# A change to a kernel

A Trainium2 kernel in raw Bass. Each change is traced through the code before it is run; then its result is given, and at the end why.

## The inputs

From the reference program:

~~~python
D_MODEL = 1024
BATCH = 1
SEQ = 2048
DEPTH = 1
ATTN_HEADS = 8
ATTN_KV_HEADS = 2
ATTN_HEAD_DIM = 64
ATTN_GROUP = ATTN_HEADS // ATTN_KV_HEADS
WINDOW = 128
ATTN_BLOCK = 128
ROT_DIM = ATTN_HEAD_DIM // 4
ROPE_THETA = 500000.0
ATTN_Q_WIDTH = ATTN_HEADS * ATTN_HEAD_DIM
ATTN_KV_WIDTH = ATTN_KV_HEADS * ATTN_HEAD_DIM
DN_HEADS = 4
DN_KEY_DIM = 128
DN_VAL_DIM = 128
DN_CONV = 4
DN_CHUNK = 64
DN_K_WIDTH = DN_HEADS * DN_KEY_DIM
DN_V_WIDTH = DN_HEADS * DN_VAL_DIM
DN_CONV_DIM = 2 * DN_K_WIDTH + DN_V_WIDTH
MIX_WIDTH = ATTN_Q_WIDTH + DN_V_WIDTH
FFN_HIDDEN = ((-(-8 * D_MODEL // 3) + 255) // 256) * 256
NORM_EPS = 1e-6
IN_SPLIT_SIZES = (ATTN_Q_WIDTH, ATTN_KV_WIDTH, ATTN_KV_WIDTH, DN_CONV_DIM,
                  DN_HEADS, DN_HEADS, DN_V_WIDTH, D_MODEL, D_MODEL)
IN_WIDTH = sum(IN_SPLIT_SIZES)
kernel_name = "hybrid_swa_sink_gdn_swiglu_adaln"
F32 = jnp.float32
_drawn_inputs = setup_inputs
def setup_inputs(seed: int = 0) -> dict:
    key = jax.random.key(seed)
    ks = jax.random.split(key, 24)
    D = D_MODEL
    def nrm(k, shape, fan_in):
        return jax.random.normal(k, shape, F32) * (fan_in ** -0.5)
    def gain(k, shape):
        return 1.0 + 0.02 * jax.random.normal(k, shape, F32)
    x = jax.random.normal(ks[0], (BATCH, SEQ, D), F32)
    c = jax.random.normal(ks[1], (BATCH, D), F32)
    offset = jax.random.randint(ks[2], (BATCH, 1), 0, 4096, dtype=jnp.int32)
    positions = offset + jnp.arange(SEQ, dtype=jnp.int32)[None, :]
    dt = jnp.exp(jax.random.uniform(ks[13], (DEPTH, DN_HEADS), F32,
                                    jnp.log(0.001), jnp.log(0.1)))
    return {
        "x": x,
        "c": c,
        "positions": positions,
        "ada_w": nrm(ks[3], (DEPTH, D, 6 * D), D),
        "ada_b": 0.01 * jax.random.normal(ks[4], (DEPTH, 6 * D), F32),
        "norm1_g": gain(ks[5], (DEPTH, D)),
        "w_in": nrm(ks[6], (DEPTH, D, IN_WIDTH), D),
        "conv_w": nrm(ks[7], (DEPTH, DN_CONV, 1, DN_CONV_DIM), DN_CONV),
        "q_norm_g": gain(ks[8], (DEPTH, ATTN_HEAD_DIM)),
        "k_norm_g": gain(ks[9], (DEPTH, ATTN_HEAD_DIM)),
        "sinks": 0.5 * jax.random.normal(ks[10], (DEPTH, ATTN_HEADS), F32),
        "a_log": jnp.log(jax.random.uniform(ks[11], (DEPTH, DN_HEADS), F32, 1.0, 16.0)),
        "dt_bias": dt + jnp.log(-jnp.expm1(-dt)),
        "dn_norm_g": gain(ks[12], (DEPTH, DN_VAL_DIM)),
        "w_branch": nrm(ks[14], (DEPTH, MIX_WIDTH, D), ATTN_Q_WIDTH),
        "w_out": nrm(ks[15], (DEPTH, D, D), D),
        "norm2_g": gain(ks[16], (DEPTH, D)),
        "w_gate_up": nrm(ks[17], (DEPTH, D, 2 * FFN_HIDDEN), D),
        "w_down": nrm(ks[18], (DEPTH, FFN_HIDDEN, D), FFN_HIDDEN),
    }
def setup_inputs(seed=0):
    import zlib
    import numpy as np
    out = dict(_drawn_inputs(seed))
    spreads = {}
    factors = {'ada_b': 3.852,
     'norm1_g': 6.297,
     'q_norm_g': 36.043,
     'k_norm_g': 33.046,
     'sinks': 200.0,
     'dn_norm_g': 22.564,
     'norm2_g': 15.323}
    for name, (base, spread) in spreads.items():
        noise = np.random.default_rng([zlib.crc32(name.encode()), seed]).standard_normal(out[name].shape)
        drawn = base * np.exp(spread * noise) if base else spread * noise
        out[name] = __import__('jax').numpy.asarray(drawn.astype(out[name].dtype))
    for name, factor in factors.items():
        out[name] = (out[name] * factor).astype(out[name].dtype)
    return out
~~~

## The kernel

This version passes the check below. Parts that the changes do not touch are left out, as marked.

~~~python
import concourse.bass as bass
from concourse import mybir
import numpy as np
P = 128
D = 1024
SEQ = 2048
HEADS, KV_HEADS, HEAD_DIM = 8, 2, 64
GROUP = HEADS // KV_HEADS
ROT = HEAD_DIM // 4
THETA = 500000.0
DN_HEADS, DN_DIM, TAPS = 4, 128, 4
FFN = 2816
EPS = 1e-6
KD = D // P
BLK = 512
NB = SEQ // BLK
NT = BLK // P
QKW = (HEADS + KV_HEADS) * HEAD_DIM
ATW = QKW + KV_HEADS * HEAD_DIM
DNT = 3 * DN_HEADS
NFT = FFN // P
FFN_GROUPS = ((0, 8), (8, 8), (16, 6))
# ... lines 23 to 29 left out
U_DN = 0
U_BA = U_DN + DNT
U_AT = U_BA + 1
U_Z = U_AT + 2 * (ATW // 256)
U_GATE = U_Z + 4
U_BRANCH = U_GATE + 2 * KD
U_OUT = U_BRANCH + KD
U_FFN = U_OUT + 8
U_PER = U_FFN + 2 * NFT + 8 * len(FFN_GROUPS)
RING = 3
assert U_PER % RING == 0 and U_PER == 123
UW = 1024
J_DN = 0
# ... lines 43 to 47 left out
J_OUT = J_BRANCH + 2 * KD
J_FFN = J_OUT + 8
J_PER = J_FFN + 2 * NFT + 8 * len(FFN_GROUPS)
# ... lines 51 to 58 left out
def evacuators():
    who = ["A"] * J_BRANCH + ["V"] * (J_FFN - J_BRANCH)
    for _, count in FFN_GROUPS:
        who += ["A", "V"] * count + ["V"] * 8
# ... lines 63 to 74 stand in the diff
    kinds += ["two banks"] * KD + ["token"] * 4
# ... lines 76 to 87 left out
    def __init__(self, sem, per, before=0):
        self.sem, self.per, self.before = sem, per, before
    def at(self, b, n):
        return b * self.per + (self.before + n)
def layer_program(nc, x, cond, pos, ada_w, ada_bc, ada_br, g1, g2, qkg, sinks, a_log, dt_bias, conv_w,
                  dn_g, wstream, out):
    fp32, fp32r, i8, i32 = mybir.dt.float32, mybir.dt.float32r, mybir.dt.int8, mybir.dt.int32
# ... lines 95 to 98 left out
    def at(name, shape, dt, offset):
        t = nc.alloc_sbuf_tensor_at(name, shape, dt, offset=offset)
        return t, offset + -(-int(np.prod(shape[1:])) * size[dt] // 32) * 32
    def sb(name, shape, dt=fp32):
        t, top[0] = at(name, shape, dt, top[0])
        return t
    w_raw = [sb(f"w_raw{s}", [P, UW]) for s in range(RING)]
    w_hi = [sb(f"w_hi{s}", [P, UW], fp32r) for s in range(RING)]
    w_lo = [sb(f"w_lo{s}", [P, UW], fp32r) for s in range(RING)]
    zone1 = top[0]
    h_hi, o = at("h_hi", [P, KD, BLK], fp32r, zone1)
    h_lo, top[0] = at("h_lo", [P, KD, BLK], fp32r, o)
# ... lines 111 to 114 left out
    h2_hi, o = at("h2_hi", [P, KD, BLK], fp32r, zone2)
    h2_lo, o = at("h2_lo", [P, KD, BLK], fp32r, o)
    ada_buf = [at(f"ada_buf{k}", [P, KD, 512], fp32, zone2 + k * KD * 512 * 4)[0] for k in range(2)]
# ... lines 118 to 121 left out
    kdup, o = at("kdup", [P, KV_HEADS, 2, HEAD_DIM], fp32, o)
# ... lines 123 to 135 stand in the diff
    HW = [P, DN_HEADS, P]
    t_q, o = at("t_q", HW, fp32, zone5)
# ... lines 138 to 168 left out
    xs, o = at("xs", [P, 2, D], fp32, zone5)
    nf, o = at("nf", [P, 2, D], fp32, o)
# ... lines 171 to 190 left out
    ones = sb("ones", [P, P])
# ... lines 192 to 194 left out
    gains = sb("gains", [P, 2, HEAD_DIM])
    cosb = sb("cosb", [P, SEQ // P, ROT // 2])
    sinb = sb("sinb", [P, SEQ // P, ROT // 2])
    taps = sb("taps", [P, DNT, TAPS])
    mod_a = sb("mod_a", [P, 2, KD])
    mod_b = sb("mod_b", [P, 2, KD])
    nrm_g = sb("nrm_g", [P, 2, KD])
    cbias = sb("cbias", [P, 6, KD])
    dng = sb("dng", [P, 1])
# ... lines 204 to 209 left out
    cs = sb("cs", [P, KD])
    dtb = sb("dtb", [P, DN_HEADS])
    nea = sb("nea", [P, DN_HEADS])
    al = sb("al", [P, DN_HEADS])
    snk = sb("snk", [P, HEADS])
# ... lines 215 to 221 left out
    d_rq, d_qs = sb("d_rq", [P, DN_HEADS]), sb("d_qs", [P, DN_HEADS])
# ... lines 223 to 229 stand in the diff
    ang_r, o = at("ang_r", [P, NPOS, ROT // 2], fp32, o)
    gb = nc.alloc_psum_tensor("gb", [P, 4 * 512], fp32)
    mb = nc.alloc_psum_tensor("mb", [P, 4 * 512], fp32)
    def bank(j):
        return gb[:, (j % 4) * 512:(j % 4) * 512 + 512]
    def pair(j):
# ... lines 236 to 241 stand in the diff
        return ap.rearrange("p (a b) n -> p b a n", b=2)
# ... lines 243 to 248 left out
    def sig(name, per, before=0):
        return Signal(nc.alloc_semaphore(name), per, before)
    w_loaded = [sig(f"w_loaded{s}", 16 * U_PER // RING) for s in range(RING)]
    w_high = sig("w_high", U_PER)
    w_ready = sig("w_ready", U_PER, RING)
    full = sig("full", J_PER, J_PER)
    half_done = sig("half_done", HALVES, HALVES)
    a_evac = sig("a_evac", A_PER, A_PER)
    v_evac = sig("v_evac", V_PER, V_PER)
    conv_done = sig("conv_done", DNT)
# ... lines 259 to 265 stand in the diff
    x1_done = sig("x1_done", 4)
    stored = sig("stored", 64, 64)
# ... lines 268 to 271 left out
        sig(s, NT) for s in ("at_squared", "at_ssq", "at_rstd", "qk_ready", "qk_turned", "qT_ready")]
# ... lines 273 to 277 left out
        sig(s, NT) for s in ("tok_turned", "d_sq", "d_ssq", "d_rstd", "kn_ready", "kdec_ready", "kn_turned",
                             "knT_ready", "clipped", "decays")]
    gram, na_ready, na_turned, nT_ready = [
        sig(s, NT) for s in ("gram", "na_ready", "na_turned", "nT_ready")]
# ... lines 282 to 288 left out
    o_sq, o_ssq, o_rstd, o_ready, o_turned, dn_saved = [
        sig(s, NT) for s in ("o_sq", "o_ssq", "o_rstd", "o_ready", "o_turned", "dn_saved")]
# ... lines 291 to 303 stand in the diff
    places = ffn_places()
    x_t = x.rearrange("(b t p) d -> b p t d", t=NT, p=P)
    out_t = out.rearrange("(b t p) d -> b p t d", t=NT, p=P)
    with nc.Block() as block:
        @block.sync
# ... lines 309 to 360 stand in the diff
            pool.memset(tri[:, :], 1.0)
# ... lines 362 to 396 left out
            pool.drain().then_inc(pool_set, 1)
# ... lines 398 to 405 stand in the diff
                    power(d_rs[:, :], d_ss[:, :], 2 * DN_HEADS, d_ssq, d_ssq.at(b, t + 1), d_rstd)
# ... lines 407 to 412 left out
                for i in range(NT + 1):
# ... lines 414 to 440 stand in the diff
            def norm_squares(n, src):
                act.activation(n_scr[:, :], src, ACT.Square, accum_out=n_ss[:, n % 2:n % 2 + 1]).then_inc(n_sq.sem, 1)
            def norm_high(n, value, hi):
                act.wait_ge(n_full.sem, value)
                t = n % NT
                act.activation(hi[:, :, t * P:t * P + P], nf[:, n % 2, :].rearrange("p (k n) -> p k n", k=KD), ACT.Copy
                               ).then_inc(n_high.sem, 1)
            def store_columns(b, c):
                part = slice(c * 256, c * 256 + 256)
                act.wait_ge(x1_done.sem, x1_done.at(b, c + 1))
                act.dma_start(out_t[b, :, :, part], x1[:, :, part]).then_inc(stored.sem, 16)
            act.wait_ge(pool_set, 1)
            for t in range(NT):
                act.wait_ge(xs_loaded[t % 2].sem, 16 * (t // 2 + 1))
# ... lines 455 to 465 stand in the diff
                        split(b, U_DN + c + 2)
                        if c == 0:
                            act.wait_ge(stored.sem, stored.at(b, 0))
                        act.wait_ge(full.sem, full.at(b, J_DN + c + 1))
                        act.activation(qkv[:, c, HALO:], bank(J_DN + c), ACT.Copy).then_inc(a_evac.sem, 1)
# ... lines 471 to 474 left out
                act.wait_ge(full.sem, full.at(b, J_BA + 2))
# ... lines 476 to 596 left out
                for gi, (u0, j0, f0, count) in enumerate(places):
                    for f in range(count + 1):
                        if f < count:
                            split(b, u0 + 2 * f + 2)
                            split(b, u0 + 2 * f + 3)
                            act.wait_ge(full.sem, full.at(b, j0 + 2 * f + 1))
                            act.activation(hs[f % 2][:, :], bank(j0 + 2 * f), ACT.Silu).then_inc(a_evac.sem, 1)
                        if f:
                            if f == 1 and gi:
                                act.wait_ge(full.sem, full.at(b, j0))
# ... lines 607 to 616 stand in the diff
                        split(b, u0 + 2 * count + c + 2)
                        if gi == 2 and c in (3, 5, 7):
# ... lines 619 to 621 left out
        def _(dve):
# ... lines 623 to 634 left out
            for quarter, dst in ((0.0, ang_r), (0.25, ang)):
# ... lines 636 to 641 left out
                src = ang
                for part in (T1, T2, T3):
                    dve.scalar_tensor_tensor(dst[:, :, :], turn[:, :, :], -part, src[:, :, :], ALU.mult, ALU.add)
                    dve.drain()
                    src = dst
                if quarter:
                    dve.tensor_scalar(dst[:, :, :], dst[:, :, :], float(np.pi / 2), None, ALU.add)
                    dve.drain()
# ... lines 650 to 685 stand in the diff
                    else:
                        dve.drain()
                        last = dve.scalar_tensor_tensor(total, buf[:, k, :], cs[:, k:k + 1], total, ALU.mult, ALU.add)
# ... lines 689 to 694 stand in the diff
            def norm_mean(n, value):
                dve.wait_ge(n_sq.sem, value)
                dve.tensor_scalar(n_ss[:, n % 2:n % 2 + 1], n_ss[:, n % 2:n % 2 + 1], 1.0 / D, EPS, ALU.mult, ALU.add
                                  ).then_inc(n_ms.sem, 1)
            def norm_rows(n, value, src, dst):
                dve.wait_ge(n_pow.sem, value)
                dve.tensor_scalar(dst, src, n_rs[:, n % 2:n % 2 + 1], None, ALU.mult).then_inc(n_xn.sem, 1)
            def norm_modulate(n, value, which):
                dve.wait_ge(n_turn.sem, value)
                ps = mb[:, (n % 2) * 1024:(n % 2) * 1024 + 1024].rearrange("p (k n) -> p k n", k=KD)
                f = nf[:, n % 2, :].rearrange("p (k n) -> p k n", k=KD)
                dve.tensor_tensor(f, ps, mod_a[:, which, :].unsqueeze(2).to_broadcast([P, KD, P]), ALU.mult)
                dve.drain()
                dve.tensor_tensor(f, f, mod_b[:, which, :].unsqueeze(2).to_broadcast([P, KD, P]), ALU.add
                                  ).then_inc(n_full.sem, 1)
            def norm_low(n, value, hi, lo):
                dve.wait_ge(n_high.sem, value)
                t = n % NT
                dve.tensor_tensor(lo[:, :, t * P:t * P + P], nf[:, n % 2, :].rearrange("p (k n) -> p k n", k=KD),
                                  hi[:, :, t * P:t * P + P].bitcast(fp32), ALU.subtract).then_inc(n_ready.sem, 1)
# ... lines 715 to 755 stand in the diff
            def prepare(b, t, step):
                heads = lambda a: a.rearrange("p (h d) -> p h d", d=HEAD_DIM)
# ... lines 758 to 788 left out
            for b in range(NB):
                for c in range(DNT):
# ... lines 791 to 795 left out
                    dve.wait_ge(a_evac.sem, a_evac.at(b, J_DN + c + 1))
# ... lines 797 to 799 left out
                    dve.tensor_scalar(a, qkv[:, c, 0:BLK], taps[:, c, 0:1], None, ALU.mult)
                    for k in range(1, TAPS):
# ... lines 802 to 807 stand in the diff
                dve.wait_ge(ba_turned.sem, ba_turned.at(b, 1))
                dve.tensor_tensor(g_a[:, :, :], ba[:, :, 4:8], dtb[:, :].unsqueeze(1).to_broadcast(TH), ALU.add
# ... lines 810 to 830 left out
                dve.tensor_tensor(g_c[:, :, :], g_c[:, :, :], g_a[:, :, :], ALU.add)
# ... lines 832 to 839 stand in the diff
                dve.tensor_tensor(g_nbe[:, :, :], g_nb[:, :, :], g_egc[:, :, :], ALU.mult).then_inc(g_nbe_ready.sem, 1)
                for u in range(U_Z, U_GATE):
                    split(b, u + 2)
# ... lines 843 to 848 stand in the diff
                        wait_alone(dve, own_copied, own_copied.at(b, 2 * t + g + 1))
# ... lines 850 to 969 left out
                def add_columns(j, c, row, done=None):
                    part = slice(c * 256, c * 256 + 256)
# ... lines 972 to 985 left out
                for i in range(NT + 2):
# ... lines 987 to 998 stand in the diff
                for gi, (u0, j0, f0, count) in enumerate(places):
                    for f in range(count + 1):
                        if f < count:
# ... lines 1002 to 1004 left out
                            dve.wait_ge(full.sem, full.at(b, j0 + 2 * f + 2))
# ... lines 1006 to 1008 left out
                        if f:
# ... lines 1010 to 1021 stand in the diff
                        split(b, u0 + 2 * count + 2 * c + 2)
                        split(b, u0 + 2 * count + 2 * c + 3)
                        add_columns(j0 + 2 * count + 2 * c, c, 1, x1_done if gi == 2 else None)
        @block.tensor
# ... lines 1026 to 1044 stand in the diff
                pe.wait_ge(n_xn.sem, value)
                for k in range(KD):
# ... lines 1047 to 1060 stand in the diff
                s, per = (a_evac, A_PER) if who == "A" else (v_evac, V_PER)
                n = WHO[:k + 1].count(who) if k >= 0 else WHO[:k % J_PER + 1].count(who) - per
                pe.wait_ge(s.sem, s.at(b, n))
            def by_feature(b, u, j, hi, lo, kk=range(KD), first=0, count=None):
                s, n = u % RING, 3 * len(kk)
                count = n if count is None else count
                if first == 0:
                    pe.wait_ge(w_ready.sem, w_ready.at(b, u + 1))
                    free_bank(b, j)
                for i in range(first, first + count):
                    k, part = kk[i // 3], i % 3
# ... lines 1072 to 1097 left out
            for b in range(NB):
                def token_chunk(u, j, hi, lo, kn=4, ready=None):
                    for half in range(2):
                        if ready is not None:
                            ready(half)
                        last = by_token(b, u + half, j, half, hi, lo, kn)
# ... lines 1104 to 1129 stand in the diff
                    left = [0]
# ... lines 1131 to 1262 left out
                def branch(i, side):
# ... lines 1264 to 1276 left out
                    if side:
                        last.then_inc(full.sem, 2)
# ... lines 1279 to 1284 left out
                    branch(i, 1)
# ... lines 1286 to 1319 stand in the diff
                    for c in range(4):
# ... lines 1321 to 1324 left out
def kernel(x, c, positions, ada_w, ada_b, norm1_g, w_in, conv_w, q_norm_g, k_norm_g, sinks, a_log, dt_bias,
# ... lines 1326 to 1333 left out
    def token(w, r0, kn, n0):
        part = w[r0:r0 + kn * P, n0:n0 + 256].reshape(kn, P, 256).transpose(1, 0, 2).reshape(P, kn * 256)
# ... lines 1336 to 1372 left out
    for name, a in ins.items():
        a = arr(a)
        arrays[f"in_{name}"] = a
        args.append(nc.dram_tensor(f"in_{name}", a.shape, mybir.dt.from_np(a.dtype), kind="ExternalInput").ap())
    args.append(nc.dram_tensor("out_0", (SEQ, D), mybir.dt.float32, kind="ExternalOutput").ap())
# ... lines 1378 to 1380 left out
~~~

## The check

Each version is built for the chip and then run in the instruction-level simulator with its race detector on. The run must end, and the outputs must be finite and agree with the reference within bounds. A version can fail by a data race, a semaphore race, a deadlock, NaN or inf, wrong values, a read of memory that it has not written, or a refusal by the build. The simulator fills memory that was never written with NaN and refuses most reads of bytes that still belong to an earlier tile.

## Change 1, to the kernel above

~~~diff
--- before.py
+++ after.py
@@ -63,12 +63,10 @@
     return who
 WHO = evacuators()
 A_PER, V_PER = WHO.count("A"), WHO.count("V")
-ADA_ORDER = (0, 1, 2, 3, 4, 6, 5, 7, 10, 8, 11, 9)
-ADA_BUFFERS = 3
+ADA_FIRST, ADA_TURNS = 4, 12
 def is_gate(chunk):
     return chunk // 2 in (2, 5)
-def sums_through(turn):
-    return sum(not is_gate(c) for c in ADA_ORDER[:turn + 1])
+ADA_ISSUE = {0: (4, 5), 8: (6,), 11: (7,), 14: (8,), 17: (9,), 20: (10,), 22: (11,)}
 def last_uses():
     found, j, halves = [], 0, 0
     kinds = ["bank"] * DNT + ["two banks"] + ["token"] * 5 + ["bank"] * (2 * KD)
@@ -123,13 +121,13 @@
     hid_hi, o = at("hid_hi", [P, 8, BLK], fp32r, zone3)
     hid_lo, top[0] = at("hid_lo", [P, 8, BLK], fp32r, o)
     ada_sum, o = at("ada_sum", [P, 2, 512], fp32, zone3)
-    bias_row, o = at("bias_row", [P, 2, D], fp32, o)
+    bias_row, place_pos = at("bias_row", [P, 2, D], fp32, o)
     zone4 = top[0]
     qkv, o = at("qkv", [P, DNT, HALO + BLK], fp32, zone4)
     oT_hi, o = at("oT_hi", [P, 8, BLK], fp32r, zone4)
     oT_lo, top[0] = at("oT_lo", [P, 8, BLK], fp32r, o)
     x1, o = at("x1", [P, NT, D], fp32, zone4)
-    ada_buf.append(at("ada_buf2", [P, KD, 512], fp32, zone4)[0])
+    ada_buf += [at(f"ada_buf{2 + k}", [P, KD, 512], fp32, zone4 + k * KD * 512 * 4)[0] for k in range(2)]
     z_act = sb("z_act", [P, NT, DN_HEADS * DN_DIM])
     gate_row = sb("gate_row", [P, 2, D])
     zone5 = top[0]
@@ -223,7 +221,7 @@
     o_ss, o_rs = sb("o_ss", [P, DN_HEADS]), sb("o_rs", [P, DN_HEADS])
     n_ss, n_rs = sb("n_ss", [P, 2]), sb("n_rs", [P, 2])
     NPOS = SEQ // P
-    pos_i, o = at("pos_i", [P, NPOS], i32, zone5)
+    pos_i, o = at("pos_i", [P, NPOS], i32, place_pos)
     pos_f, o = at("pos_f", [P, NPOS], fp32, o)
     ang, o = at("ang", [P, NPOS, ROT // 2], fp32, o)
     turn, o = at("turn", [P, NPOS, ROT // 2], fp32, o)
@@ -236,6 +234,10 @@
         return gb[:, (j % 4) * 512:(j % 4) * 512 + 1024].rearrange("p (t n) -> p t n", t=NT)
     def m(i, heads=4):
         return mb[:, i * 512:i * 512 + heads * P].rearrange("p (h n) -> p h n", h=heads)
+    def first_columns(turn):
+        return gb[:, 1536 + 4 * turn:1536 + 4 * turn + 4]
+    def ada_bank(turn):
+        return mb[:, (2 + turn % 2) * 512:(2 + turn % 2) * 512 + 512]
     def halves(g, old):
         return mb[:, g * 1024:g * 1024 + 1024].rearrange("p (b w n) -> p b w n", b=2, w=4)[:, :, 2 * old:2 * old + 2, :]
     def by_parity(ap):
@@ -259,7 +261,7 @@
     silu_done = sig("silu_done", DNT, 2)
     n_sq, n_ms, n_pow, n_xn, n_turn, n_full, n_high, n_ready = [
         sig(f"n_{s}", 8, 4) for s in ("sq", "ms", "pow", "xn", "turn", "full", "high", "ready")]
-    n_scaled = sig("n_scaled", NT)
+    n_scaled = sig("n_scaled", NT, NT)
     xs_loaded = [sig(f"xs_loaded{k}", 32, 32) for k in range(2)]
     x1_loaded = sig("x1_loaded", 16)
     x1_out = sig("x1_out", 1)
@@ -291,13 +293,14 @@
     oT_high, oT_ready = sig("oT_high", 2), sig("oT_ready", 2)
     gate_open, mg_full, mg_high, mg_ready = [sig(s, KD) for s in ("gate_open", "mg_full", "mg_high", "mg_ready")]
     hid_high, hid_ready = sig("hid_high", NFT), sig("hid_ready", NFT)
-    consts_in, pool_set, pos_in = [nc.alloc_semaphore(s) for s in ("consts_in", "pool_set", "pos_in")]
-    ada_in = [nc.alloc_semaphore(f"ada_in{k}") for k in range(ADA_BUFFERS)]
+    consts_in, cond_in, bias_in, pool_set, pos_in = [
+        nc.alloc_semaphore(s) for s in ("consts_in", "cond_in", "bias_in", "pool_set", "pos_in")]
+    ada_in = [nc.alloc_semaphore(f"ada_in{k}") for k in range(4)]
     c_silu, ada_done, ada_prod, ada_read, ang_done, sin_done, nea_exp = [
         nc.alloc_semaphore(s) for s in ("c_silu", "ada_done", "ada_prod", "ada_read", "ang_done", "sin_done",
                                         "nea_exp")]
     alone = nc.alloc_semaphore("alone")
-    N_CONSTS = 11
+    N_CONSTS, N_COND = 6, 4
     def wait_alone(eng, signal, value):
         eng.wait_ge(signal.sem, value)
         eng.sem_inc(alone, 1)
@@ -309,52 +312,52 @@
         def _(sp):
             for s in (w_ready, full, half_done, a_evac, v_evac, silu_done, stored, s_ready):
                 sp.sem_inc(s.sem, s.before)
-            for dst, src in ((cs, cond), (cbias, ada_bc), (nrm_g, None), (gains, qkg), (taps, conv_w), (dng, dn_g),
-                             (snk, sinks), (al, a_log), (dtb, dt_bias)):
-                if dst is nrm_g:
-                    sp.dma_start(nrm_g[:, 0, :], g1).then_inc(consts_in, 16)
-                    sp.dma_start(nrm_g[:, 1, :], g2).then_inc(consts_in, 16)
-                elif dst in (snk, al, dtb):
-                    sp.dma_start(dst[:, :], src.to_broadcast([P, src.shape[1]])).then_inc(consts_in, 16)
+            sp.dma_start(cs[:], cond).then_inc(cond_in, 16)
+            sp.dma_start(pos_i[:, :], pos).then_inc(pos_in, 16)
+            for i in range(2):
+                sp.dma_start(xs[:, i, :], x_t[0, :, i, :]).then_inc(xs_loaded[i].sem, 16)
+            sp.dma_start(cbias[:], ada_bc).then_inc(cond_in, 16)
+            sp.dma_start(nrm_g[:, 0, :], g1).then_inc(cond_in, 16)
+            sp.dma_start(nrm_g[:, 1, :], g2).then_inc(cond_in, 16)
+            for turn in range(2):
+                sp.dma_start(ada_buf[turn][:, :, :], ada_w[turn]).then_inc(ada_in[turn], 16)
+            for i in (2, 3):
+                sp.wait_ge(n_turn.sem, i - 1)
+                sp.dma_start(xs[:, i % 2, :], x_t[0, :, i, :]).then_inc(xs_loaded[i % 2].sem, 16)
+            for turn in range(2, ADA_FIRST):
+                sp.dma_start(ada_buf[turn][:, :, :], ada_w[turn]).then_inc(ada_in[turn], 16)
+            def load_unit(b, u):
+                sp.wait_ge(w_ready.sem, b * U_PER + (u + 1))
+                sp.dma_start(w_raw[u % RING][:, :], wstream[u]).then_inc(w_loaded[u % RING].sem, 16)
+            def load_later(turn):
+                if turn - 2 < ADA_FIRST:
+                    sp.wait_ge(ada_prod, turn - 3)
                 else:
-                    sp.dma_start(dst[:], src).then_inc(consts_in, 16)
-            sp.dma_start(bias_row[:, :, :], ada_br.to_broadcast([P, 2 * D]).rearrange("p (a n) -> p a n", a=2)
-                         ).then_inc(consts_in, 16)
-            sp.dma_start(pos_i[:, :], pos).then_inc(pos_in, 16)
-            for turn, c in enumerate(ADA_ORDER):
-                if turn == 2:
-                    sp.wait_ge(ang_done, 2)
-                    sp.wait_ge(sin_done, 2)
-                    for i in range(2):
-                        sp.dma_start(xs[:, i, :], x_t[0, :, i, :]).then_inc(xs_loaded[i].sem, 16)
-                if turn in (6, 7):
-                    i = turn - 4
-                    sp.wait_ge(n_turn.sem, i - 1)
-                    sp.dma_start(xs[:, i % 2, :], x_t[0, :, i, :]).then_inc(xs_loaded[i % 2].sem, 16)
-                if turn >= ADA_BUFFERS:
-                    former = turn - ADA_BUFFERS
-                    if is_gate(ADA_ORDER[former]):
-                        sp.wait_ge(ada_prod, former + 1)
-                    else:
-                        sp.wait_ge(ada_done, sums_through(former))
-                sp.dma_start(ada_buf[turn % ADA_BUFFERS][:, :, :], ada_w[c]).then_inc(ada_in[turn % ADA_BUFFERS], 16)
+                    sp.wait_ge(ada_done, turn - 2 - ADA_FIRST + 1)
+                sp.dma_start(ada_buf[turn % 2][:, :, :], ada_w[turn]).then_inc(ada_in[turn % 2], 16)
+            for dst, src in ((gains, qkg), (taps, conv_w), (dng, dn_g)):
+                sp.dma_start(dst[:], src).then_inc(consts_in, 16)
+            for dst, src in ((snk, sinks), (al, a_log), (dtb, dt_bias)):
+                sp.dma_start(dst[:, :], src.to_broadcast([P, src.shape[1]])).then_inc(consts_in, 16)
             for b in range(NB):
                 for u in range(U_PER):
                     if u == U_OUT + 5:
                         sp.wait_ge(full.sem, full.at(b, J_OUT))
                         sp.dma_start(x1[:, :, :], x_t[b]).then_inc(x1_loaded.sem, 16)
+                    if b == 0 and u in ADA_ISSUE:
+                        for turn in ADA_ISSUE[u]:
+                            load_later(turn)
+                    if b == 0 and u == 3:
+                        sp.dma_start(bias_row[:, :, :], ada_br.to_broadcast([P, 2 * D]).rearrange("p (a n) -> p a n", a=2)
+                                     ).then_inc(bias_in, 16)
                     for i in range(NT):
-                        if u == U_FFN + 8 + 10 * i:
+                        if u == U_FFN + 8 + 10 * i and b < NB - 1:
                             if i < 2:
                                 sp.wait_ge(n_turn.sem, n_turn.at(b, 3 + i - 1))
                             else:
                                 sp.wait_ge(n_turn.sem, n_turn.at(b, 4 + i - 1))
-                            sp.dma_start(xs[:, i % 2, :], x_t[(b + 1) % NB, :, i, :]).then_inc(xs_loaded[i % 2].sem, 16)
-                    sp.wait_ge(w_ready.sem, b * U_PER + (u + 1))
-                    sp.dma_start(w_raw[u % RING][:, :], wstream[u]).then_inc(w_loaded[u % RING].sem, 16)
-            for u in range(2):
-                sp.wait_ge(w_ready.sem, NB * U_PER + u + 1)
-                sp.dma_start(w_raw[u % RING][:, :], wstream[u]).then_inc(w_loaded[u % RING].sem, 16)
+                            sp.dma_start(xs[:, i % 2, :], x_t[b + 1, :, i, :]).then_inc(xs_loaded[i % 2].sem, 16)
+                    load_unit(b, u)
             sp.wait_ge(stored.sem, 64 + 64 * NB)
         @block.gpsimd
         def _(pool):
@@ -398,8 +401,15 @@
             def power(dst, src, width, ready, value, done):
                 pool.wait_ge(ready.sem, value)
                 pool.tensor_tensor(dst, src, minus_half[:, 0:width], ALU.pow).then_inc(done.sem, 1)
+            def shift_rows(n, value, which):
+                f = nf[:, n % 2, :].rearrange("p (k n) -> p k n", k=KD)
+                pool.wait_ge(n_scaled.sem, value)
+                pool.tensor_tensor(f, f, mod_b[:, which, :].unsqueeze(2).to_broadcast([P, KD, P]), ALU.add
+                                   ).then_inc(n_full.sem, 1)
             for i in range(NT):
                 power(n_rs[:, i % 2:i % 2 + 1], n_ss[:, i % 2:i % 2 + 1], 1, n_ms, i + 1, n_pow)
+            for i in range(NT):
+                shift_rows(i, i + 1, 0)
             for b in range(NB):
                 power(a_rs[:, :], a_ss[:, :], HEADS + KV_HEADS, at_ssq, at_ssq.at(b, 1), at_rstd)
                 for t in range(NT):
@@ -414,27 +424,21 @@
                     if i < NT:
                         power(n_rs[:, i % 2:i % 2 + 1], n_ss[:, i % 2:i % 2 + 1], 1, n_ms, n_ms.at(b, i + 1), n_pow)
                     if i:
-                        f = nf[:, (i - 1) % 2, :].rearrange("p (k n) -> p k n", k=KD)
-                        pool.wait_ge(n_scaled.sem, n_scaled.at(b, i))
-                        pool.tensor_tensor(f, f, mod_b[:, 1, :].unsqueeze(2).to_broadcast([P, KD, P]), ALU.add
-                                           ).then_inc(n_full.sem, 1)
-                for i in range(NT, 2 * NT):
+                        shift_rows(i - 1, n_scaled.at(b, i), 1)
+                for i in range(NT, 2 * NT if b < NB - 1 else NT):
                     power(n_rs[:, i % 2:i % 2 + 1], n_ss[:, i % 2:i % 2 + 1], 1, n_ms, n_ms.at(b, i + 1), n_pow)
         @block.scalar
         def _(act):
-            act.wait_ge(consts_in, 16 * N_CONSTS)
+            act.wait_ge(cond_in, 16 * N_COND)
             act.activation(cs[:, :], cs[:, :], ACT.Silu).then_inc(c_silu, 1)
-            act.activation(nea[:, :], al[:, :], ACT.Exp).then_inc(nea_exp, 1)
-            act.wait_ge(ang_done, 1)
-            act.activation(sinb[:, :, :], ang_r[:, :, :], ACT.Sin).then_inc(sin_done, 1)
-            act.wait_ge(ang_done, 2)
-            act.activation(cosb[:, :, :], ang[:, :, :], ACT.Sin).then_inc(sin_done, 1)
             def unit_used(b, u):
                 which, n = LAST_USE[u % U_PER]
                 signal = full if which == "full" else half_done
                 act.wait_ge(signal.sem, signal.at(b, n + u // U_PER * signal.per))
             def split(b, u):
                 s = u % RING
+                if b * U_PER + u >= NB * U_PER:
+                    return
                 act.wait_ge(w_loaded[s].sem, b * w_loaded[s].per + 16 * (u // RING + 1))
                 unit_used(b, u - RING)
                 act.activation(w_hi[s][:, :], w_raw[s][:, :], ACT.Copy).then_inc(w_high.sem, 1)
@@ -455,11 +459,16 @@
                 if t:
                     act.wait_ge(n_xn.sem, t)
                 norm_squares(t, xs[:, t % 2, :])
-                if t:
-                    norm_high(t - 1, t, h_hi)
-            norm_high(NT - 1, NT, h_hi)
             split(0, 0)
             split(0, 1)
+            for t in range(NT):
+                norm_high(t, t + 1, h_hi)
+            act.wait_ge(ang_done, 1)
+            act.activation(sinb[:, :, :], ang_r[:, :, :], ACT.Sin).then_inc(sin_done, 1)
+            act.wait_ge(ang_done, 2)
+            act.activation(cosb[:, :, :], ang[:, :, :], ACT.Sin).then_inc(sin_done, 1)
+            act.wait_ge(consts_in, 16 * N_CONSTS)
+            act.activation(nea[:, :], al[:, :], ACT.Exp).then_inc(nea_exp, 1)
             for b in range(NB):
                 for c in range(DNT + 1):
                     if c < DNT:
@@ -607,10 +616,10 @@
                             act.wait_ge(v_evac.sem, v_evac.at(b, WHO[:j0 + 2 * f].count("V")))
                             act.activation(hid_hi[:, f - 1, :], hf[(f - 1) % 2][:, :], ACT.Copy
                                            ).then_inc(hid_high.sem, 1)
-                        if gi < 2 and f in (2, 6):
+                        if b < NB - 1 and gi < 2 and f in (2, 6):
                             act.wait_ge(xs_loaded[n1 % 2].sem, xs_loaded[n1 % 2].at(b, 16 * (n1 // 2 + 1)))
                             norm_squares(n1, xs[:, n1 % 2, :])
-                        if gi < 2 and f in (4, 8):
+                        if b < NB - 1 and gi < 2 and f in (4, 8):
                             norm_high(n1, n_full.at(b, 4 + n1 + 1), h_hi)
                             n1 += 1
                     for c in range(8):
@@ -650,36 +659,30 @@
                 dve.tensor_scalar(dst[:, :, :], dst[:, :, :], 3.1415925, -3.1415925, ALU.min, ALU.max
                                   ).then_inc(ang_done, 1)
                 dve.drain()
-            dve.wait_ge(consts_in, 16 * N_CONSTS)
-            dve.wait_ge(nea_exp, 1)
-            dve.tensor_scalar(nea[:, :], nea[:, :], -1.0, None, ALU.mult)
-            dve.tensor_scalar(gains[:, 0, :], gains[:, 0, :], HEAD_DIM ** -0.5, None, ALU.mult)
-            dve.wait_ge(sin_done, 2)
-            dve.wait_ge(c_silu, 1)
             def modulation(turn):
-                c = ADA_ORDER[turn]
-                v, half = divmod(c, 2)
+                v, half = divmod(turn, 2)
                 dve.wait_ge(ada_prod, turn + 1)
-                ps = bank(turn)
-                if is_gate(c):
+                if is_gate(turn):
                     r = 0 if v == 2 else 1
-                    dve.tensor_tensor(gate_row[:, r, half * 512:half * 512 + 512], ps,
+                    dve.wait_ge(bias_in, 16)
+                    dve.tensor_tensor(gate_row[:, r, half * 512:half * 512 + 512], ada_bank(turn),
                                       bias_row[:, r, half * 512:half * 512 + 512], ALU.add).then_inc(ada_read, 1)
                 else:
                     dst = (mod_b if v in (0, 3) else mod_a)[:, v // 3, half * 4:half * 4 + 4]
-                    dve.tensor_tensor(dst, ps[:, 0:4], cbias[:, v, half * 4:half * 4 + 4], ALU.add).then_inc(ada_read, 1)
-                if c in (3, 9):
+                    ps = first_columns(turn) if turn < ADA_FIRST else ada_bank(turn)[:, 0:4]
+                    dve.tensor_tensor(dst, ps, cbias[:, v, half * 4:half * 4 + 4], ALU.add).then_inc(ada_read, 1)
+                if turn in (3, 9):
                     dve.drain()
                     dve.tensor_scalar(mod_a[:, v // 3, :], mod_a[:, v // 3, :], 1.0, None, ALU.add)
                     dve.drain()
                     dve.tensor_tensor(mod_a[:, v // 3, :], mod_a[:, v // 3, :], nrm_g[:, v // 3, :], ALU.mult)
                     dve.drain()
             def ada_sums(turn):
-                n = sums_through(turn) - 1
-                buf, total = ada_buf[turn % ADA_BUFFERS], ada_sum[:, n % 2, :]
-                dve.wait_ge(ada_in[turn % ADA_BUFFERS], 16 * (turn // ADA_BUFFERS + 1))
+                n = turn - ADA_FIRST
+                buf, total = ada_buf[turn % 2], ada_sum[:, n % 2, :]
+                dve.wait_ge(ada_in[turn % 2], 16 * (n // 2 + 2))
                 if n >= 2:
-                    dve.wait_ge(ada_prod, [t for t in range(12) if sums_through(t) == n - 1][0] + 1)
+                    dve.wait_ge(ada_prod, turn - 1)
                 for k in range(KD):
                     if k == 0:
                         last = dve.tensor_scalar(total, buf[:, k, :], cs[:, 0:1], None, ALU.mult)
@@ -689,6 +692,8 @@
                 last.then_inc(ada_done, 1)
             def split(b, u):
                 s = u % RING
+                if b * U_PER + u >= NB * U_PER:
+                    return
                 dve.wait_ge(w_high.sem, b * U_PER + (u + 1))
                 dve.tensor_tensor(w_lo[s][:, :], w_raw[s][:, :], w_hi[s][:, :].bitcast(fp32), ALU.subtract
                                   ).then_inc(w_ready.sem, 1)
@@ -715,41 +720,34 @@
             def scale_tile(t):
                 norm_mean(t, t + 1)
                 norm_rows(t, t + 1, xs[:, t % 2, :], xs[:, t % 2, :])
-            ada_sums(0)
-            ada_sums(1)
-            modulation(0)
-            scale_tile(0)
-            ada_sums(2)
-            modulation(1)
-            scale_tile(1)
-            ada_sums(3)
-            modulation(2)
-            modulation(3)
-            norm_modulate(0, 1, 0)
-            ada_sums(5)
-            modulation(4)
-            norm_low(0, 1, h_hi, h_lo)
-            norm_modulate(1, 2, 0)
-            scale_tile(2)
-            ada_sums(7)
-            modulation(5)
-            modulation(6)
-            norm_low(1, 2, h_hi, h_lo)
-            norm_modulate(2, 3, 0)
-            scale_tile(3)
-            ada_sums(9)
-            modulation(7)
-            modulation(8)
-            norm_low(2, 3, h_hi, h_lo)
-            norm_modulate(3, 4, 0)
-            ada_sums(11)
-            modulation(9)
-            modulation(10)
-            norm_low(3, 4, h_hi, h_lo)
-            modulation(11)
-            dve.drain()
+            def scale_rows(n, value, which):
+                ps = mb[:, (n % 2) * 1024:(n % 2) * 1024 + 1024].rearrange("p (k n) -> p k n", k=KD)
+                dve.wait_ge(n_turn.sem, value)
+                dve.tensor_tensor(nf[:, n % 2, :].rearrange("p (k n) -> p k n", k=KD), ps,
+                                  mod_a[:, which, :].unsqueeze(2).to_broadcast([P, KD, P]), ALU.mult
+                                  ).then_inc(n_scaled.sem, 1)
+            for t in range(NT):
+                scale_tile(t)
             split(0, 0)
             split(0, 1)
+            dve.wait_ge(cond_in, 16 * N_COND)
+            dve.wait_ge(c_silu, 1)
+            for early in range(ADA_FIRST):
+                modulation(early)
+            scale_rows(0, 1, 0)
+            scale_rows(1, 2, 0)
+            norm_low(0, 1, h_hi, h_lo)
+            scale_rows(2, 3, 0)
+            norm_low(1, 2, h_hi, h_lo)
+            scale_rows(3, 4, 0)
+            norm_low(2, 3, h_hi, h_lo)
+            norm_low(3, 4, h_hi, h_lo)
+            dve.wait_ge(consts_in, 16 * N_CONSTS)
+            dve.wait_ge(nea_exp, 1)
+            dve.tensor_scalar(nea[:, :], nea[:, :], -1.0, None, ALU.mult)
+            dve.tensor_scalar(gains[:, 0, :], gains[:, 0, :], HEAD_DIM ** -0.5, None, ALU.mult)
+            dve.wait_ge(sin_done, 2)
+            dve.drain()
             NH = HEADS + KV_HEADS
             q3 = qk[:, :].rearrange("p (h d) -> p h d", d=HEAD_DIM)
             rot = q3[:, :, 0:ROT].rearrange("p h (a d) -> p h a d", a=2)
@@ -802,6 +800,10 @@
                         dve.drain()
                         last = dve.scalar_tensor_tensor(a, qkv[:, c, k:k + BLK], taps[:, c, k:k + 1], a, ALU.mult, ALU.add)
                     last.then_inc(conv_done.sem, 1)
+                    if b == 0 and c in (2, 5, 8, 11):
+                        ada_sums(ADA_FIRST + c // 3)
+                    if b == 0 and c in (9, 11):
+                        modulation(4 + (c - 9) // 2)
                 for u in range(U_BA, U_AT + 2):
                     split(b, u + 2)
                 ba = mb[:, 0:NT * 8].rearrange("p (t n) -> p t n", t=NT)
@@ -832,8 +834,17 @@
                 dve.drain()
                 dve.tensor_tensor(g_g[:, :, :], g_c[:, :, :], nea[:, :].unsqueeze(1).to_broadcast(TH), ALU.mult
                                   ).then_inc(g_ready.sem, 1)
+                if b == 0:
+                    modulation(6)
+                    ada_sums(8)
                 for u in range(U_AT + 2, U_Z):
                     split(b, u + 2)
+                    if b == 0 and u == U_AT + 3:
+                        modulation(7)
+                        ada_sums(9)
+                    if b == 0 and u == U_AT + 5:
+                        modulation(8)
+                        ada_sums(10)
                 dve.wait_ge(g_cp.sem, g_cp.at(b, 1))
                 dve.tensor_tensor(g_r[:, :, :], gcs[:, 1], gcs[:, 0], ALU.subtract).then_inc(g_diff.sem, 1)
                 dve.wait_ge(g_all.sem, g_all.at(b, 1))
@@ -843,6 +854,12 @@
                     if u == U_Z:
                         for step in range(6):
                             prepare(b, 0, step)
+                    if b == 0 and u == U_Z + 1:
+                        modulation(9)
+                        ada_sums(11)
+                if b == 0:
+                    modulation(10)
+                    modulation(11)
                 for t in range(NT):
                     dve.tensor_copy(sc[:, :, P:P + 1], snk[:, :].unsqueeze(2))
                     for g in range(2):
@@ -987,12 +1004,8 @@
                     if i < NT:
                         norm_mean(i, n_sq.at(b, i + 1))
                     if 1 <= i <= NT:
-                        ps = mb[:, ((i - 1) % 2) * 1024:((i - 1) % 2) * 1024 + 1024].rearrange("p (k n) -> p k n", k=KD)
                         dve.drain()
-                        dve.wait_ge(n_turn.sem, n_turn.at(b, i))
-                        dve.tensor_tensor(nf[:, (i - 1) % 2, :].rearrange("p (k n) -> p k n", k=KD), ps,
-                                          mod_a[:, 1, :].unsqueeze(2).to_broadcast([P, KD, P]), ALU.mult
-                                          ).then_inc(n_scaled.sem, 1)
+                        scale_rows(i - 1, n_turn.at(b, i), 1)
                     if i >= 2:
                         norm_low(i - 2, n_high.at(b, i - 1), h2_hi, h2_lo)
                 n1 = 0
@@ -1010,12 +1023,12 @@
                             dve.wait_ge(hid_high.sem, hid_high.at(b, f0 + f))
                             dve.tensor_tensor(hid_lo[:, f - 1, :], hf[(f - 1) % 2][:, :], hid_hi[:, f - 1, :].bitcast(fp32),
                                               ALU.subtract).then_inc(hid_ready.sem, 1)
-                        if gi < 2 and f in (2, 6):
+                        if b < NB - 1 and gi < 2 and f in (2, 6):
                             norm_mean(n1, n_sq.at(b, 4 + n1 + 1))
                             norm_rows(n1, n_pow.at(b, 4 + n1 + 1), xs[:, n1 % 2, :], xs[:, n1 % 2, :])
-                        if gi < 2 and f in (3, 7):
+                        if b < NB - 1 and gi < 2 and f in (3, 7):
                             norm_modulate(n1, n_turn.at(b, 4 + n1 + 1), 0)
-                        if gi < 2 and f in (4, 8):
+                        if b < NB - 1 and gi < 2 and f in (4, 8):
                             norm_low(n1, n_high.at(b, 4 + n1 + 1), h_hi, h_lo)
                             n1 += 1
                     for c in range(4):
@@ -1026,19 +1039,24 @@
         def _(pe):
             pe.wait_ge(pool_set, 1)
             pe.wait_ge(c_silu, 1)
-            def ada_product(turn):
-                if turn >= 4:
-                    pe.wait_ge(ada_read, turn - 3)
-                if is_gate(ADA_ORDER[turn]):
-                    pe.wait_ge(ada_in[turn % ADA_BUFFERS], 16 * (turn // ADA_BUFFERS + 1))
+            def ada_first(turn):
+                pe.wait_ge(ada_in[turn], 16)
+                for j in range(4):
                     for k in range(KD):
-                        last = pe.matmul(bank(turn), cs[:, k:k + 1].to_broadcast([P, P]),
-                                         ada_buf[turn % ADA_BUFFERS][:, k, :], start=(k == 0), stop=(k == KD - 1))
+                        last = pe.matmul(first_columns(turn)[:, j:j + 1], ada_buf[turn][:, k, j * P:j * P + P], cs[:, k:k + 1],
+                                         start=(k == 0), stop=(k == KD - 1))
+                last.then_inc(ada_prod, 1)
+            def ada_later(turn):
+                n = turn - ADA_FIRST
+                pe.wait_ge(ada_done, n + 1)
+                if n >= 2:
+                    pe.wait_ge(ada_read, turn - 1)
+                total = ada_sum[:, n % 2, :]
+                if is_gate(turn):
+                    last = pe.matmul(ada_bank(turn), ones[:, :], total, start=True, stop=True)
                 else:
-                    n = sums_through(turn) - 1
-                    pe.wait_ge(ada_done, n + 1)
                     for k in range(4):
-                        last = pe.matmul(bank(turn)[:, k:k + 1], ada_sum[:, n % 2, k * P:k * P + P], ones[:, 0:1],
+                        last = pe.matmul(ada_bank(turn)[:, k:k + 1], total[:, k * P:k * P + P], ones[:, 0:1],
                                          start=True, stop=True)
                 last.then_inc(ada_prod, 1)
             def norm_turn(n, value):
@@ -1047,14 +1065,14 @@
                     last = pe.transpose(mb[:, (n % 2) * 1024 + k * P:(n % 2) * 1024 + k * P + P],
                                         xs[:, n % 2, k * P:k * P + P], ident[:, :])
                 last.then_inc(n_turn.sem, 1)
-            for turn in range(12):
-                ada_product(turn)
-                if turn == 3:
-                    norm_turn(0, 1)
-                    norm_turn(1, 2)
-                elif turn in (5, 7):
-                    norm_turn(turn // 2, turn // 2 + 1)
-            pe.wait_ge(ada_read, 12)
+            norm_turn(0, 1)
+            norm_turn(1, 2)
+            for turn in range(ADA_FIRST):
+                ada_first(turn)
+            for t in (2, 3):
+                pe.wait_ge(n_scaled.sem, t - 1)
+                norm_turn(t, t + 1)
+            pe.wait_ge(ada_read, ADA_FIRST)
             def free_bank(b, j):
                 k = j - 4
                 who = WHO[k % J_PER]
@@ -1104,26 +1122,58 @@
                         if half == 0:
                             last.then_inc(half_done.sem, 1)
                     last.then_inc(full.sem, 2)
+                def half_unit(u, j, half, hi, lo):
+                    s, part_cols = u % RING, slice(half * 256, half * 256 + 256)
+                    if half == 0:
+                        pe.wait_ge(w_ready.sem, w_ready.at(b, u + 1))
+                        free_bank(b, j)
+                    for i in range(3 * KD):
+                        k, part = divmod(i, 3)
+                        w = (w_lo if part == 2 else w_hi)[s][:, k * P:k * P + P]
+                        r = (lo if part == 1 else hi)[:, k, part_cols]
+                        last = pe.matmul(bank(j)[:, part_cols], w, r, start=(i == 0), stop=(i == 3 * KD - 1))
+                    if half:
+                        last.then_inc(full.sem, 1)
                 def feature_unit(u, j, hi, lo, steps=1):
                     by_feature(b, u, j, hi, lo).then_inc(full.sem, steps)
-                pe.wait_ge(n_ready.sem, n_ready.at(b, 0))
-                for c in range(DNT):
+                if b == 0:
+                    for half in range(2):
+                        pe.wait_ge(n_ready.sem, 2 * half + 2)
+                        for c in range(2):
+                            half_unit(U_DN + c, J_DN + c, half, h_hi, h_lo)
+                else:
+                    pe.wait_ge(n_ready.sem, n_ready.at(b, 0))
+                for c in range(2 if b == 0 else 0, DNT):
                     feature_unit(U_DN + c, J_DN + c, h_hi, h_lo)
+                    if b == 0 and c in (7, 10):
+                        ada_later(4 + (c - 7) // 3)
                 feature_unit(U_BA, J_BA, h_hi, h_lo, steps=2)
+                if b == 0:
+                    ada_later(6)
                 token_chunk(U_AT, J_AT, h_hi, h_lo)
+                if b == 0:
+                    ada_later(7)
                 pe.wait_ge(n_full.sem, n_full.at(b, 0))
                 wait_alone(pe, a_evac, a_evac.at(b, WHO[:J_BA + 2].count("A")))
                 for t in range(NT):
                     last = pe.transpose(mb[:, t * 8:t * 8 + 8], ba_sb[:, t * P:t * P + P], ident[0:8, 0:8])
                 last.then_inc(ba_turned.sem, 1)
                 token_chunk(U_AT + 2, J_AT + 2, h_hi, h_lo)
+                if b == 0:
+                    ada_later(8)
                 token_chunk(U_AT + 4, J_AT + 4, h_hi, h_lo)
+                if b == 0:
+                    ada_later(9)
                 pe.wait_ge(g_ready.sem, g_ready.at(b, 1))
                 g2d = g_g[:, :, :].rearrange("p t h -> p (t h)")
                 pe.matmul(mb[:, 512:528], tri[:, :], g2d, start=True, stop=True)
                 pe.matmul(mb[:, 528:544], ones[:, :], g2d, start=True, stop=True).then_inc(g_sums.sem, 1)
                 token_chunk(U_Z, J_Z, h_hi, h_lo)
+                if b == 0:
+                    ada_later(10)
                 token_chunk(U_Z + 2, J_Z + 2, h_hi, h_lo)
+                if b == 0:
+                    ada_later(11)
                 turn_qk(b, 0)
                 for t in range(NT):
                     cols = slice(t * P, t * P + P)
@@ -1286,34 +1336,21 @@
                 for c in range(4):
                     token_chunk(U_OUT + 2 * c, J_OUT + 2 * c, mg_hi, mg_lo,
                                 ready=(lambda half: pe.wait_ge(mg_ready.sem, mg_ready.at(b, 4 * half + 4))) if c == 0 else None)
-                def first_unit(up, half):
-                    u, j, s = U_FFN + up, J_FFN + up, (U_FFN + up) % RING
-                    part_cols = slice(half * 256, half * 256 + 256)
-                    if half == 0:
-                        pe.wait_ge(w_ready.sem, w_ready.at(b, u + 1))
-                        free_bank(b, j)
-                    for i in range(3 * KD):
-                        k, part = divmod(i, 3)
-                        w = (w_lo if part == 2 else w_hi)[s][:, k * P:k * P + P]
-                        r = (h2_lo if part == 1 else h2_hi)[:, k, part_cols]
-                        last = pe.matmul(bank(j)[:, part_cols], w, r, start=(i == 0), stop=(i == 3 * KD - 1))
-                    if half:
-                        last.then_inc(full.sem, 1)
                 for i in range(NT):
                     if i >= 2:
                         pe.wait_ge(n_scaled.sem, n_scaled.at(b, i - 1))
                     norm_turn(i, n_xn.at(b, i + 1))
                 pe.wait_ge(n_ready.sem, n_ready.at(b, 2))
-                first_unit(0, 0)
-                first_unit(1, 0)
+                half_unit(U_FFN + 0, J_FFN + 0, 0, h2_hi, h2_lo)
+                half_unit(U_FFN + 1, J_FFN + 1, 0, h2_hi, h2_lo)
                 pe.wait_ge(n_ready.sem, n_ready.at(b, NT))
-                first_unit(0, 1)
-                first_unit(1, 1)
+                half_unit(U_FFN + 0, J_FFN + 0, 1, h2_hi, h2_lo)
+                half_unit(U_FFN + 1, J_FFN + 1, 1, h2_hi, h2_lo)
                 n1 = 0
                 for gi, (u0, j0, f0, count) in enumerate(places):
                     for f in range(1 if gi == 0 else 0, count):
                         feature_unit(u0 + 2 * f, j0 + 2 * f, h2_hi, h2_lo)
-                        if gi < 2 and f in (3, 7):
+                        if b < NB - 1 and gi < 2 and f in (3, 7):
                             norm_turn(n1, n_xn.at(b, 4 + n1 + 1))
                             n1 += 1
                         feature_unit(u0 + 2 * f + 1, j0 + 2 * f + 1, h2_hi, h2_lo)
~~~

### Trace

1. Hunks in order.
- Constants: `ADA_ORDER` goes; turns 0 to 11 run in order, with `ADA_FIRST` 4 and `ADA_ISSUE`.
- Layout: `pos_i` moves behind `bias_row` in zone3. `ada_buf` gets four buffers, two in zone2 and two in zone4.
- PSUM: `first_columns(turn)` is `gb[:, 1536+4*turn : +4]`; `ada_bank(turn)` is `mb` bank 2 or 3.
- Signals: `n_scaled` gets before 4, and `cond_in`, `bias_in` and four `ada_in` appear.
- SP: new load order, with later chunks inside the unit loop; the two extra weight loads go.
- Pool: `shift_rows` also serves the first norm.
- ACT: squares, two splits, highs, then Sin and Exp.
- DVE: modulation is spread over block 0.
- PE: `ada_first`, `ada_later`, `half_unit`; last-block prefetch norms are dropped.

2. Are the constants complete? `cond_in` gets cs, cbias, g1, g2 = 64 = 16*4. `consts_in` gets gains, taps, dng, snk, al, dtb = 96 = 16*6. DVE waits on `cond_in` before cbias and nrm_g, and on `consts_in` before gains and taps. `bias_in` is met before each gate row. These agree.

3. Can the opening deadlock? PE runs `norm_turn(0)` and `norm_turn(1)`. SP waits for n_turn 1 and 2, loads xs 2 and 3, then chunks 2 and 3, then weights (`w_ready` starts at 3). DVE scales four tiles, then `split(0,0)` and `split(0,1)`, which need units 0 and 1; SP reaches those with no wait on DVE's splits. PE goes through four `ada_first`, then waits for n_scaled 1, which follows `modulation(3)` and hence ada_prod 4. No cycle.

4. Do the `ada_in` counts match? Turn 4: n=0, `16*(0//2+2)` = 32 on slot 0, its second load. Turn 7: n=3, 48 on slot 1, the third. Turn 11: n=7, 80, the fifth. SP reuse: turn 4 waits for ada_prod 1, turn 6 for ada_done 1, turn 11 for ada_done 6, which is `ada_sums(9)`, the former reader of slot 1. All match.

5. Can the later turns lock? U_AT = 13 and U_Z = 19.
- DVE c=8: `ada_sums(6)` needs ada_prod 5, made after PE's c=7. DVE at c=8 has already waited for evacuation 9, so PE is past it.
- DVE c=11: `ada_sums(7)` needs ada_prod 6, made after c=10.
- PE `ada_later(7)` stands before ba_turned. It needs ada_done 4 and ada_read 6, both from DVE c=11, before DVE's wait on ba_turned.
- SP at u=20 waits for ada_done 5, from `ada_sums(8)`, before DVE's `split` of unit 20.
- PE `ada_later(11)` needs ada_done 8 and ada_read 10, from `ada_sums(11)` and `modulation(9)` at U_Z+1. They need ada_prod 10, which PE makes before the g_sums matmuls.
Progress is assured over the printed lines.

6. Are the operands legal and the arithmetic right? `ada_first` multiplies a [128,128] fp32 stationary block by `cs[:, k:k+1]` into [P,1], eight k per column. Each column's group ends before the next `start`, so clearing bits across bank 3 leaves finished data alone. A gate turn uses `ones` against a [P,512] sum, one full bank. Both give the product.

7. Who else touches gb bank 3 meanwhile? All four early turns lie in columns 1536 to 1551, one 2 KiB bank. PE's loop is `pe.wait_ge(ada_in[turn], 16)` followed by matmuls, with no wait on `ada_read` until `pe.wait_ge(ada_read, ADA_FIRST)` after all turns. DVE's `modulation(0)` waits only for `ada_prod` >= 1 and reads `first_columns(0)`. PE turns 1, 2 and 3 are therefore unordered with that read, and all four partition quadrants are used. The PSUM page of the Trainium skill makes the conflict unit bank and quadrant, not address; disjoint columns still collide. The former code gave turns 0 to 3 four separate banks.

8. Does another wait hide it? Before modulation DVE has waited for pos_in, n_sq, n_pow, w_high, cond_in and c_silu. None is signalled by PE after turns 1 to 3; n_turn 1 and 2, which let xs 2 and 3 load, precede turn 0. Unit 0's load is issued after chunk 3's, but neither load waits for PE's turn 3. If PE runs turn 3 while DVE has reached `modulation(0)`, the accesses overlap. Nothing printed excludes it.

9. Do the bank 2 and 3 uses in mb have the same fault? `ada_later` alternates banks, and turn t waits for ada_read t-1, covering turn t-2. The first writes follow n_ready 4, so scaled rows have been read. After turn 11, though, PE goes on to `turn_qk(b, 0)` with no wait for ada_read 12, where the old code had one. DVE's `modulation(10)` and `modulation(11)` come after `prepare` for tile 0. Attention uses `halves(1, ...)`, also banks 2 and 3; its gating lines are left out, so this is a second open hazard.

10. Is zone3 free so long? `ada_sum` takes zone3+0 to 4095 and `bias_row` the next 8192 bytes, now live until `modulation(11)`. `kdup` is declared just before `hid_hi` at zone3, and its chain's start is left out. If that chain begins at zone3, attention evacuations or `prepare` overwrite these bytes. The printed lines do not settle it.

11. Do the nf buffers hold? `scale_rows(2)` follows `norm_low(0)`, which waited for n_high 1, hence for Pool's shift of tile 0. This closes for both slots.

12. Does zone4 hold? The buffers there are read by PE turns 2 and 3. ACT's first qkv write waits on `full`, incremented by a later matmul; closed for those writes. The halo writer is not printed.

13. Does the end drain? For b=3 loads, squares, powers, turns and lows all carry the same guard, and `split` returns at unit 492 or above on both engines. Counts stay paired.

14. Weighing: synchronisation counts and arithmetic hold. The earliest fault is PE writing gb bank 3 for a later early turn while DVE reads an earlier turn's columns. The missing ada_read 12 wait and the zone3 lifetime also point to unordered accesses. The forecast is a data race, by bank conflict. The doubt is whether the splits' delay keeps the two apart in the simulated run and whether the detector judges by bank without overlap.

Verdict before the run: it fails with a data race (chance of passing: 38 in 100).

### Result

The version failed with a data race.

~~~text
PsumBankConflict: PSUM bank conflict (core 0): DVE READ(gb) and the earlier PE WRITE(gb) both use PSUM bank 3, partitions 0-31, and nothing orders them: the earlier instruction is PE instruction #117 and engine DVE is only synchronized with PE instructions through #80.
Prior Instruction I-10940 :  PE Matmult out=[dt.float32@gb_set+1548:[[2048, 128], [1, 1]]] in=[dt.float32@cs_157_set+4:[[8, 128], [1, 1]], dt.float32@ada_buf3_80_set+2048:[[4096, 128], [1, 128]]] start_tensor_calc=False stop_tensor_calc=False tile_size=(128, 128) tile_position=(0, 0) 
Current Instruction I-5189 : DVE TensorTensor wait:S[ada_prod]>=1 out=[dt.float32@mod_b_146_set:[[16, 128], [1, 4]]] in=[dt.float32@gb_set+1536:[[2048, 128], [1, 4]], dt.float32@cbias_148_set:[[48, 128], [1, 4]]] op=AluOpType.add  update:S[ada_read]++1
~~~

## Trying a fix

Step 7 already found this fault. The message's write to `gb` at 1548 is turn 3's column group, and its read at 1536 is `modulation(0)`, which waits only for `ada_prod` >= 1. The read must wait for all four early products. Step 9's missing `ada_read` 12 wait is mended too.

~~~diff
--- before.py
+++ after.py
@@ -662,5 +662,5 @@
             def modulation(turn):
                 v, half = divmod(turn, 2)
-                dve.wait_ge(ada_prod, turn + 1)
+                dve.wait_ge(ada_prod, max(turn + 1, ADA_FIRST))
                 if is_gate(turn):
                     r = 0 if v == 2 else 1
@@ -1175,4 +1175,5 @@
                 if b == 0:
                     ada_later(11)
+                    pe.wait_ge(ada_read, 12)
                 turn_qk(b, 0)
                 for t in range(NT):
~~~

All four early products now end before DVE first reads bank 3, and PE writes that bank again only after `ada_read` 4. No early product needs a modulation, so no cycle arises. The new PE wait needs only splits whose former weight units PE has already used; an ACT wait on `turn_qk` in left-out lines could still close a cycle. The larger risk is hidden: the zone3 rows or the zone2 and zone4 buffers may overlap attention data that block 0 writes. Chance of passing: 66 in 100.

The patched version failed with a data race.

~~~text
RaceCondition: Single-core race (core 0)
WRITE(nf_116) without proper synchronization with prior op READ(nf_116) which is DVE instruction #43, but this WRITE is only synchronized with DVE instructions through #41.
Prior Instruction I-5206 : DVE TensorTensor wait:S[n_high]>=1 out=[dt.float32r@h_lo_59_set:[[4096, 128], [512, 8], [1, 128]]] in=[dt.float32@nf_116_set:[[2048, 128], [1, 1024]], dt.float32@h_hi_58_set:[[4096, 128], [512, 8], [1, 128]]] op=AluOpType.subtract  update:S[n_ready]++1
Current Instruction I-5208 : DVE TensorTensor wait:S[n_turn]>=3 out=[dt.float32@nf_116_set:[[2048, 128], [1, 1024]]] in=[dt.float32@mb_set:[[2048, 128], [1, 1024]], dt.float32@mod_a_145_set:[[16, 128], [1, 8], [0, 128]]] op=AluOpType.mult  update:S[n_scaled]++1
~~~

### A second try, on top of the first

The first try's fault is gone: the bank conflict no longer shows, and a data race that it hid does. The earlier instruction, DVE #43, is the subtract of `norm_low(0, 1, h_hi, h_lo)`, which reads `nf` slot 0. The multiply that waits for `n_turn` >= 3 is `scale_rows(2, 3, 0)`, which writes the same slot and is ordered only through DVE #41. Step 11 trusted the `n_high` wait, but that orders ACT's and Pool's use of the slot and not the end of DVE's own read, and issue order on DVE does not supply it. The change's new opening put the two side by side; block-end calls have a `dve.drain()` before `scale_rows`. `norm_low(1, ...)` before `scale_rows(3, 4, 0)` has the same slip on slot 1. Each pair needs a drain between.

~~~diff
--- before.py
+++ after.py
@@ -738,6 +738,8 @@
             scale_rows(1, 2, 0)
             norm_low(0, 1, h_hi, h_lo)
+            dve.drain()
             scale_rows(2, 3, 0)
             norm_low(1, 2, h_hi, h_lo)
+            dve.drain()
             scale_rows(3, 4, 0)
             norm_low(2, 3, h_hi, h_lo)
~~~

Each drain ends DVE's read of an `nf` slot before the slot is rewritten, and Pool's later add is ordered through `n_scaled`. The drains wait only for DVE work already issued, so they add no cycle and change no count. What remains open is block 0: `ada_sum` and `bias_row` stay live in zone3 beside left-out attention buffers, and the halo writer in zone4 is not printed. A further hidden race is possible, though none follows from the printed lines. Chance of passing: 68 in 100.

The patched version passed the check.

The run confirms that neither the bank conflict nor the `nf` race is left; it was not run on a chip. The `max` keeps the four results in one bank and cures that conflict, giving up the overlap of `modulation(0)` to `modulation(2)` with later early products. The drains cure the second fault. The wait for `ada_read` 12 answers a hazard that rests on left-out lines; no run tested it alone.

## Why change 1 failed

What decides the first fault, by the message and the Trainium skill's PSUM page alike, is that an unordered PE write and DVE read conflict per bank and quadrant, disjoint columns or not. Before the change the early turns had a bank each, which protected these lines.

The second fault's rule, as the detector applies it, is that two DVE instructions on the same bytes, one of them a write, need a drain or a wait that covers the earlier one's completion. Before the change, the `dve.drain()` inside `norm_modulate(1, 2, 0)` stood between `norm_low(0, ...)` and the next write of slot 0, and the one inside `norm_modulate(2, 3, 0)` did so for slot 1.

A chip would be harmed by the bank conflict when the accesses overlap: the PSUM page reports `PSUM_COLLISION` and mostly wrong data for the reader. Whether they overlap on a chip was not run. The second message reports a missing order between a DVE read and a later DVE write; whether a chip would give wrong data there was not run either.

The trace in hindsight. Step 7 decided the first fault, with the bank arithmetic and the missing `ada_read` wait, but its claim that turn 1 is unordered with `modulation(0)` is false, and so is step 8's claim that no earlier wait of DVE follows PE's turn 1. `ADA_ISSUE[0]` is `(4, 5)`, so SP runs `load_later(4)` and `load_later(5)` before it loads unit 0, and these wait for `ada_prod` 1 and 2. DVE's `split(0, 0)` waits for `w_high`, which follows that load, so turns 0 and 1 are ordered before `modulation(0)`. The 16 transposes and the 64 matmuls of two turns are the 80 PE instructions of the message. Only turns 2 and 3 were unordered with that read. Step 3 left out the same two waits of SP; they close no cycle, since the first two early products need neither a weight unit nor a split. Step 11 rests on program order: "`scale_rows(2)` follows `norm_low(0)`" holds, but "This closes for both slots" was not shown, since the wait on `n_turn` does not cover `norm_low(0)`, and the second run failed there.

Step 9's second hazard, no wait for `ada_read` 12 before `turn_qk(b, 0)`, is closed in the patched version by `pe.wait_ge(ada_read, 12)`; its failure was not run. Part of step 9 and the doubt of step 10 rested on left-out lines. The zone3 placement is unchanged in the patched version, which passed, so the simulator accepts it. Step 14's doubt is settled: the detector judges by bank, and it asks for order, not for an actual overlap in time.

To carry over. When small PSUM results that had a bank each are packed into one bank, check that every later TensorE write to that bank and quadrant is ordered with the VectorE read of the earlier result; disjoint columns do not order or separate them. When calls on one engine are regrouped, check which drain stood between two uses of the same buffer.
